# A change to a kernel

A Trainium2 kernel in Tile. Each change is traced through the code before it is run; then its result is given, and at the end why.

## The inputs

From the reference program:

~~~python
D_MODEL = 1024
BATCH = 1
SEQ = 256
DEPTH = 2
CTX_LEN = 256
GRID_W = 64
N_MIXERS = 4
Q_BLOCK = 128
ROPE_THETA = 10000.0
NORM_EPS = 1e-6
N_MOD = 9
D_FF = 2816
NEG_INF = -1e30
DA_QK_DIM = 64
DA_HEADS = D_MODEL // (2 * DA_QK_DIM)
DA_V_DIM = 2 * DA_QK_DIM
DA_QKV = 2 * DA_HEADS * 2 * DA_QK_DIM + DA_HEADS * DA_V_DIM
GA_HEAD_DIM = 128
GA_HEADS = D_MODEL // GA_HEAD_DIM
GA_KV_HEADS = 2
MLA_HEADS = 16
MLA_Q_RANK = 256
MLA_KV_RANK = 128
MLA_NOPE_DIM = 64
MLA_ROPE_DIM = 32
MLA_V_DIM = 64
SWA_HEAD_DIM = 64
SWA_HEADS = D_MODEL // SWA_HEAD_DIM
SWA_KV_HEADS = 2
WINDOW = 128
BAND = Q_BLOCK + 2 * WINDOW
DEPTH_2 = 1
HEAD_DIM = 64
DSA_GROUPS = ((128, 1), (512, 4), (2048, 16))
DSA_HEADS_PER_GROUP = 4
DSA_HEADS = DSA_HEADS_PER_GROUP * len(DSA_GROUPS)
MOBA_HEADS = 8
MOBA_BLOCK = 256
MOBA_TOPK = 3
MOBA_Q_CHUNK = 64
D_FF_2 = ((8 * D_MODEL // 3 + 127) // 128) * 128
DSA_WIDTH = DSA_HEADS * HEAD_DIM
MOBA_WIDTH = MOBA_HEADS * HEAD_DIM
EPS = 1e-6
NEG = -1e30
def setup_inputs(seed=0):
    out = dict(first_inputs(seed))
    for name, value in second_inputs(seed + 1).items():
        if name != "x":
            out[name + "_2"] = value
    return out
def setup_inputs(seed=0):
    import zlib
    import numpy as np
    out = dict(_drawn_inputs(seed))
    spreads = {}
    factors = {'da_subln': 4.321,
     'ga_q_norm': 8.0,
     'ga_k_norm': 8.0,
     'norm_ffn1_2': 8.0,
     'norm_mix_2': 8.0,
     'norm_ffn2_2': 23.447,
     'norm_final_2': 8.123}
    for name, (base, spread) in spreads.items():
        noise = np.random.default_rng([zlib.crc32(name.encode()), seed]).standard_normal(out[name].shape)
        drawn = base * np.exp(spread * noise) if base else spread * noise
        out[name] = __import__('jax').numpy.asarray(drawn.astype(out[name].dtype))
    for name, factor in factors.items():
        out[name] = (out[name] * factor).astype(out[name].dtype)
    return out
~~~

## The kernel

This version passes the check below. Parts that the changes do not touch are left out, as marked.

~~~python
from contextlib import ExitStack
import concourse.bass as bass
import concourse.tile as tile
from concourse import mybir
from concourse._compat import with_exitstack
F32 = mybir.dt.float32
F32R = mybir.dt.float32r
AF = mybir.ActivationFunctionType
ALU = mybir.AluOpType
AX = mybir.AxisListType
P = 128
D = 1024
KB = D // P
S = 256
DFF = 2816
# ... lines 16 to 35 stand in the diff
    pass
class Order:
    def __init__(self):
        self.todo = []
    def add(self, due, fn):
        self.todo.append((due, len(self.todo), fn))
# ... lines 42 to 44 left out
    def issue(self):
        for _, _, fn in sorted(self.todo, key=lambda x: x[:2]):
            fn()
class Kern:
    def __init__(self, ctx, tc, a):
        self.tc = tc
        self.nc = tc.nc
        self.a = a
        ep = lambda **kw: ctx.enter_context(tc.tile_pool(**kw))
        self.cp = ep(name="cp", bufs=1)
        self.rawp = ep(name="rawp", bufs=N_RAW)
        self.wsp = ep(name="wsp", bufs=N_WS)
        self.scrp = ep(name="scrp", bufs=N_SCR)
        self.sm = ep(name="sm", bufs=8)
        self.ar = ep(name="ar", bufs=N_ARENA)
        self.psp = ep(name="psp", bufs=8, space=bass.MemoryType.PSUM)
        self.dp = ep(name="dp", bufs=1, space=bass.MemoryType.DRAM)
        self.n = 0
        self.grow = {}
        self.rows_due = []
    def nm(self, s):
        self.n += 1
        return f"{s}{self.n}"
    def ps(self):
        return self.psp.tile([P, 512], F32, tag="ps", name=self.nm("ps"))
    def unit(self, shape, dt=F32):
        return self.ar.tile(shape, dt, tag="u", name=self.nm("u"))
    def scr(self, shape):
# ... lines 73 to 80 stand in the diff
    def split_scaled(self, hi, lo, src, scale):
        self.nc.scalar.activation(hi, src, AF.Copy, scale=scale)
        self.nc.vector.scalar_tensor_tensor(lo, src, scale, hi.bitcast(F32), ALU.mult, ALU.subtract)
    def mm3(self, out, lhi, llo, rhi, rlo, start, stop):
        mm = self.nc.tensor.matmul
        mm(out, lhi, rhi, start=start, stop=False)
        mm(out, lhi, rlo, start=False, stop=False)
        mm(out, llo, rhi, start=False, stop=stop)
    def wdma(self, src, shape):
        raw = self.rawp.tile(shape, F32, tag="raw", name=self.nm("raw"))
        self.nc.sync.dma_start(raw, src)
        return raw
    def wsplit(self, raw, arena=False):
        shape = raw.shape
        if arena:
            hi, lo = self.unit(shape, F32R), self.unit(shape, F32R)
        else:
            hi = self.wsp.tile(shape, F32R, tag="ws", name=self.nm("wh"))
            lo = self.wsp.tile(shape, F32R, tag="ws", name=self.nm("wl"))
        self.split(hi, lo, raw)
        return hi, lo
    def wload(self, src, shape, arena=False):
        return self.wsplit(self.wdma(src, shape), arena)
    def wdma256(self, w, c0):
        return [
            self.wdma(w[512 * x:512 * x + 512, c0:c0 + 256].rearrange("(k p) c -> p k c", p=P), [P, 4, 256])
            for x in range(2)
        ]
    def wcols(self, w, c0, nk=KB):
        return self.wload(w[:, c0:c0 + P].rearrange("(k p) c -> p k c", p=P), [P, nk, P])
    def wrows(self, w, k, arena=False):
        return self.wload(w[k * P:(k + 1) * P, :], [P, D], arena)
    def wpair(self, w, kp, c0, n=512, arena=False):
        return self.wload(
            w[kp * 256:(kp + 1) * 256, c0:c0 + n].rearrange("(k p) c -> p k c", p=P), [P, 2, n], arena
        )
    def setup(self):
        nc, a, cp = self.nc, self.a, self.cp
        self.ident = cp.tile([P, P], F32, name="ident")
        nc.sync.dma_start(self.ident, a["k_ident"])
        self.junk = cp.tile([P, 512], mybir.dt.bfloat16, name="junk")
        self.mhalf = cp.tile([P, 1], F32, name="mhalf")
# ... lines 123 to 126 left out
        pt = self.ps()
        nc.tensor.transpose(pt[:, 0:16], cc, self.ident[0:16, 0:16])
        self.sc = cp.tile([P, KB, 32], F32, name="sc")
        nc.vector.memset(self.sc, 0.0)
        nc.scalar.activation(
            self.sc[:, :, 0:2], pt[:, 0:16].rearrange("p (s k) -> p k s", s=2), AF.Silu
        )
        self.adab = [self.cols(a["ada_b"][0].rearrange("(k p) -> k p", p=P), 72, "adab0")]
        self.ng = self.cols(a["norm_g"].rearrange("l n (k p) -> (l n k) p", p=P), 96, "ng")
        self.mods = [cp.tile([P, 72, 2], F32, name=f"mods{i}") for i in range(2)]
# ... lines 137 to 142 stand in the diff
        nc, a, cp = self.nc, self.a, self.cp
        self.adab.append(self.cols(a["ada_b"][1].rearrange("(k p) -> k p", p=P), 72, "adab1"))
        n2 = self.scr([24, P])
        for i, nme in enumerate(("norm_ffn1_2", "norm_mix_2", "norm_ffn2_2")):
            nc.scalar.dma_start(n2[8 * i:8 * i + 8, :], a[nme].rearrange("b (k p) -> (b k) p", p=P))
        self.n2 = self.cols(None, 24, "n2c", rows=n2)
    def cols(self, src, n, name, rows=None):
        nc = self.nc
        if rows is None:
            rows = self.scr([n, P])
            nc.scalar.dma_start(rows, src)
        pt = self.ps()
        nc.tensor.transpose(pt[:, 0:n], rows, self.ident[0:n, 0:n])
# ... lines 156 to 168 stand in the diff
                    for h in range(ng // 2)]
            for g in range(ng):
                nc.tensor.matmul(
                    pm[32 * g:32 * g + 32, :], self.sc[:, k, :], raws[g // 2][:, g % 2 * 512:g % 2 * 512 + 512],
                    start=k == 0, stop=k == KB - 1,
                )
            yield
        np_ = 32 * ng
        ms = self.scr([P, 512])
        nc.scalar.activation(ms[0:np_, :], pm[0:np_, :], AF.Copy)
        yield
        pt = self.ps().rearrange("p (b c) -> p b c", c=P)
# ... lines 181 to 188 stand in the diff
                self.adab[i][:, c0:c0 + n].rearrange("p (g b) -> p g b", b=4), ALU.add)
        for j in range(3):
            if 3 * j + 1 in (2 * gi, 2 * gi + 1):
                self.mod_a(i, j)
            if 3 * j + 2 in (2 * gi, 2 * gi + 1):
                self.mod_g(i, j)
                self.rows_due.append((i, j))
    def fill(self, n=1):
        while n and self.pending:
            if next(self.pending[0], self) is self:
                self.pending.pop(0)
            else:
                n -= 1
    def mod_a(self, i, j):
        for s in range(2):
            m = 3 * j + 1
            self.nc.vector.scalar_tensor_tensor(
                self.amod[i][:, j, s, :], self.mods[i][:, m * 8:m * 8 + 8, s], 1.0,
                self.ng[:, (6 * i + 2 * j) * 8:(6 * i + 2 * j) * 8 + 8], ALU.add, ALU.mult,
            )
    def mod_g(self, i, j):
        for s in range(2):
            m = 3 * j + 2
            self.nc.vector.scalar_tensor_tensor(
                self.gmod[i][:, j, s, :], self.mods[i][:, m * 8:m * 8 + 8, s],
                1.0 if j == 1 else 0.5,
                self.ng[:, (6 * i + 2 * j + 1) * 8:(6 * i + 2 * j + 1) * 8 + 8], ALU.mult, ALU.mult,
            )
    def gate_rows(self):
        nc = self.nc
        for i, j in self.rows_due:
            pt = self.ps()
            nc.tensor.transpose(pt[0:16, 0:P], self.gmod[i][:, j, :, :].rearrange("p s k -> p (s k)"), self.ident)
            rows = self.scr([16, P])
            nc.vector.tensor_copy(rows, pt[0:16, 0:P])
            self.grow[i, j] = self.dp.tile([2, D], F32, name=f"grow{i}{j}")
            nc.sync.dma_start(self.grow[i, j].rearrange("s (k p) -> (s k) p", p=P), rows)
        self.rows_due = []
    def spread(self, row):
        g = self.unit([P, D])
        self.nc.sync.dma_start(g, row.to_broadcast([P, D]))
# ... lines 230 to 240 left out
    def rstd_of(self, ss, n, width):
        nc = self.nc
        v = self.small(width)
        nc.vector.tensor_scalar(v, ss, 1.0 / n, EPS, ALU.mult, ALU.add)
        r = self.small(width)
        nc.gpsimd.tensor_tensor(r, v, self.mhalf[:, 0:1].to_broadcast([P, width]), ALU.pow)
        return r
    def gated(self, h, y, g, half):
        nc = self.nc
        st = Rec()
        st.yg = []
        def products(k):
            if k == 0:
                st.ss = self.small(2)
            t = self.scr([P, 512])
            nc.vector.tensor_tensor(t, y[k], g[:, k * 512:(k + 1) * 512], ALU.mult)
            self.half_squares(y[k], st.ss[:, k:k + 1])
            st.yg.append(t)
        def stat():
            st.r = self.rstd(st.ss)
        def add():
            for k in range(2):
                sl = slice(k * 512, (k + 1) * 512)
                nc.vector.scalar_tensor_tensor(h[:, sl], st.yg[k], st.r, h[:, sl], ALU.mult, ALU.add)
        return [(-half, lambda: products(0)), (0.0, lambda: products(1)), (TUNE['gs'], stat), (TUNE['ga'], add)], TUNE['gt'], 0.6
    def plain(self, h, y, half, w=0.5):
        def add(k):
            sl = slice(k * 512, (k + 1) * 512)
            self.nc.vector.scalar_tensor_tensor(h[:, sl], y[k], w, h[:, sl], ALU.mult, ALU.add)
        return [(-half, lambda: add(0)), (0.0, lambda: add(1))], TUNE['pt'], half
    def begin(self, lT, nk, nt, w, tail):
        c = Rec()
        c.lT, c.nk, c.nt, c.w, c.tail = lT, nk, nt, w, tail
        c.y = [None] * nt
        c.ws = {}
        c.done = set()
        return c
# ... lines 278 to 280 left out
    def piece(self, c, t, ks, halves=(0, 1)):
        if c.y[t] is None:
            c.y[t] = [self.ps(), self.ps()]
        for hf in halves:
            sl = slice(hf * 512, (hf + 1) * 512)
            for k in ks:
                hi, lo = c.ws[k]
                self.mm3(c.y[t][hf], c.lT.at(0, k, t * P, (t + 1) * P), c.lT.at(1, k, t * P, (t + 1) * P),
                         hi[:, sl], lo[:, sl], k == 0, k == c.nk - 1)
                c.done.add((t, k))
    def contract(self, c, residual, nxt):
        nk, nt, tail = c.nk, c.nt, c.tail
        for k0 in range(0, nk - tail, 2):
            if k0 not in c.ws:
                self.load_rows(c, (k0, k0 + 1))
            for t in range(nt):
                if (t, k0) not in c.done:
                    self.piece(c, t, (k0, k0 + 1))
        ks = range(nk - tail, nk)
        self.load_rows(c, ks, arena=True)
        o = Order()
        step = 0.216 * 6 * tail
        for t in range(nt):
            for hf in range(2):
                for n in range(0, tail, TUNE['fine']):
                    o.add(step * (t + hf / 2 + n / tail / 2),
                          lambda t=t, hf=hf, n=n: self.piece(c, t, ks[n:n + TUNE['fine']], (hf,)))
        done = []
        for t in range(nt):
            steps, took, half = residual(t, c.y[t], step / 2)
            o.steps(step * (t + 1) + 0.2, steps)
            done.append((step * (t + 1) + 0.2 + took, half))
        nxt.enter(o, done, step * nt)
        o.issue()
    def to_features(self, out_hi, out_lo, src, nb, scale=1.0):
        pt = self.ps().rearrange("p (b t) -> p b t", t=P)
# ... lines 317 to 319 left out
    def transposed_probs(self, pT, p, t, nk):
        pt = self.ps().rearrange("p (b t) -> p b t", t=P)
# ... lines 322 to 325 left out
    def pipeline(self, items, stages, lags):
        for step in range(len(items) + max(x for x in lags if x is not None)):
            for fn, lag in zip(stages, lags):
                if lag is None:
                    fn(step)
                elif 0 <= step - lag < len(items):
                    fn(items[step - lag])
class Phase:
    T = S
    def __init__(self, k):
        self.k = k
        self.nc = k.nc
        self.a = k.a
        self.nt = self.T // P
# ... lines 340 to 343 left out
    def stats(self, t, half=0.0):
        k, h = self.k, self.h[t]
        st = Rec()
        def squares(hf):
            if hf == 0:
                st.ss = k.small(2)
            k.half_squares(h[:, hf * 512:(hf + 1) * 512], st.ss[:, hf:hf + 1])
        def rstd():
            st.r = k.rstd(st.ss)
        def rows():
            self.xn[t] = k.unit([P, D])
# ... lines 355 to 358 left out
    def turn(self, tiles, blocks):
# ... lines 360 to 367 left out
        c0 = tiles[0] * P
        for q, b in enumerate(blocks):
            hi, lo = self.xT.at(0, b, c0, c0 + w), self.xT.at(1, b, c0, c0 + w)
            if B is None:
                k.split_scaled(hi, lo, pt[:, q, :], A[:, b:b + 1])
            else:
                f = k.scr([P, w])
                nc.scalar.activation(f, pt[:, q, :], AF.Identity, scale=A[:, b:b + 1], bias=B[:, b:b + 1])
                nc.vector.tensor_copy(hi, f)
                nc.vector.tensor_tensor(lo, f, hi.bitcast(F32), ALU.subtract)
    def enter(self, o, done, t_end):
        self.xT = self.k.asplit(KB, self.T)
        self.xn = [None] * self.nt
        ready = []
        for t in range(self.nt):
# ... lines 383 to 385 left out
        self.go = max(t_end, ready[self.nt // 2 - 1] + (TUNE['t0'] + 3 * TUNE['tsp'] + 0.1 if self.T == 512 else TUNE['th'] + .1))
        self.ready = ready
        if self.T == 512:
            for s in range(2):
                for kk in range(4):
                    o.add(ready[2 * s + 1] + TUNE[('t0', 't1')[s]] + TUNE['tsp'] * kk,
                          lambda s=s, kk=kk: self.turn((2 * s, 2 * s + 1), (2 * kk, 2 * kk + 1)))
        else:
            for t in range(2):
                for kk in range(2):
                    o.add(ready[t] + TUNE['th'] * kk, lambda t=t, kk=kk: self.turn((t,), range(4 * kk, 4 * kk + 4)))
# ... lines 397 to 399 left out
    def columns(self, p, w, t0, t1):
        hi, lo = w
        for b in range(KB):
            self.k.mm3(p[:, t0:t1], hi[:, b, :], lo[:, b, :],
                       self.xT.at(0, b, t0, t1), self.xT.at(1, b, t0, t1), b == 0, b == KB - 1)
    def tokens(self, pp, w, kp, tiles, n=512):
        hi, lo = w
        for t in tiles:
            for q in range(2):
                b = 2 * kp + q
                self.k.mm3(pp[t][:, 0:n], self.xT.at(0, b, t * P, (t + 1) * P), self.xT.at(1, b, t * P, (t + 1) * P),
                           hi[:, q, :], lo[:, q, :], b == 0, b == KB - 1)
class Modulated(Phase):
    def __init__(self, k, i, j):
        self.i, self.j = i, j
        super().__init__(k)
    def scale(self, s):
        return self.k.amod[self.i][:, self.j, s, :]
    def bias(self, s):
        m = 3 * self.j
        return self.k.mods[self.i][:, m * 8:m * 8 + 8, s]
    def gates(self):
        self.k.gate_rows()
        self.g = [self.k.spread(self.k.grow[self.i, self.j][s:s + 1, :]) for s in range(self.nout // 2)]
    def residual(self, t, y, half):
        return self.k.gated(self.h[t], y, self.g[t // 2], half)
class Ffn:
    def next_pair(self, q, jp):
        k = self.k
        w, c0 = (self.wg, self.wu)[q]
        self.w[q] = [k.wsplit(x) for x in k.wdma256(w, c0 + jp * 256)]
        self.p[q] = [k.ps(), k.ps()]
    def lead(self, o, t_end):
        if self.T == S:
            return self.lead_tokens(o, t_end)
        k = self.k
        self.begun = S
        self.w = [None, None]
        self.p = [[None, None] for _ in range(2)]
        def dma(q):
            if q == 0:
                self.raw = [None, None]
            w, c0 = (self.wg, self.wu)[q]
            self.raw[q] = k.wdma256(w, c0)
        def split(q):
            self.w[q] = [k.wsplit(x) for x in self.raw[q]]
            self.p[q] = [k.ps(), k.ps()]
        for q in range(2):
            o.add(t_end + TUNE['wd'] + q, lambda q=q: dma(q))
            o.add(t_end + TUNE['wx'] + 4 * q, lambda q=q: split(q))
            for c in range(2):
                o.add(self.go + 5.2 * q + 2.6 * c, lambda q=q, c=c: self.half(q, c, 0, S))
    def lead_tokens(self, o, t_end):
        k = self.k
        self.w, self.p = [None, None], [[None, None] for _ in range(2)]
        self.tw, raw, self.tok = {}, {}, {}
        parts = [(0, 0), (0, 1), (1, 0)]
        def dma(jp, q):
            w, c0 = (self.wg, self.wu)[q]
            raw[jp, q] = k.wdma256(w, c0 + jp * 256)
        def split(jp, q):
            self.tw[jp, q] = [k.wsplit(x, arena=jp > 0) for x in raw[jp, q]]
        for n, (jp, q) in enumerate(parts):
            o.add(t_end + TUNE['ld'] + TUNE['lsp'] * n, lambda jp=jp, q=q: dma(jp, q))
            o.add(t_end + TUNE['ld'] + 1 + TUNE['lsp'] * n, lambda jp=jp, q=q: split(jp, q))
            for t in range(2):
                at = (self.go, self.ready[1] + TUNE['th'] + .1)[t]
                o.add(at + 2.6 * n, lambda jp=jp, q=q, t=t: self.token_half(jp, q, t))
    def token_half(self, jp, q, t):
        if q == 0:
            self.tok[jp, t] = self.k.ps()
        p = self.tok[jp, t][:, 256 * q:256 * q + 256]
        for b in range(KB):
            hi, lo = self.tw[jp, q][b // 4]
            self.k.mm3(p, self.xT.at(0, b, t * P, (t + 1) * P), self.xT.at(1, b, t * P, (t + 1) * P),
                       hi[:, b % 4, :], lo[:, b % 4, :], b == 0, b == KB - 1)
    def token_post(self, jp, t):
        k, nc = self.k, self.nc
        p = self.tok[jp, t]
        sg, hf = k.scr([P, 256]), k.scr([P, 256])
        nc.scalar.activation(sg, p[:, 0:256], AF.Silu)
        nc.vector.tensor_tensor(hf, sg, p[:, 256:512], ALU.mult)
        def turn():
            u, b0, sl = 2 * jp // 4, 2 * jp % 4, slice(t * P, (t + 1) * P)
            k.to_features(self.hT.hi[u][:, b0:b0 + 2, sl], self.hT.lo[u][:, b0:b0 + 2, sl], hf, 2)
        return turn
    def half(self, q, c, t0, t1):
        p = self.p[q][c]
        for b in range(KB):
            hi, lo = self.w[q][b // 4]
            cc = slice(c * P, (c + 1) * P)
            self.k.mm3(p[:, t0:t1], hi[:, b % 4, cc], lo[:, b % 4, cc],
                       self.xT.at(0, b, t0, t1), self.xT.at(1, b, t0, t1), b == 0, b == KB - 1)
    def post(self, j, pg, pu):
        k, T = self.k, self.T
        sg = k.scr([P, T])
        self.nc.scalar.activation(sg, pg[:, 0:T], AF.Silu)
        hf = k.scr([P, T])
        self.nc.vector.tensor_tensor(hf, sg, pu[:, 0:T], ALU.mult)
        k.split(self.hT.at(0, j), self.hT.at(1, j), hf)
# ... lines 500 to 506 stand in the diff
            first = 2
            self.begun = 0
            (w, c0) = self.wu
            self.tw[1, 1] = [k.wsplit(x) for x in k.wdma256(w, c0 + 256)]
            self.next_pair(0, first)
# ... lines 512 to 518 left out
            for t in range(2):
                late.append(self.token_post(1, t))
        for jp in range(first, NJ // 2):
            t0 = self.begun if jp == 0 else 0
            for q in range(2):
                p = self.p[q]
# ... lines 525 to 532 stand in the diff
                        self.post(2 * jp + c, pg[c], p[c])
# ... lines 534 to 539 stand in the diff
        k.contract(k.begin(self.hT, NJ, self.nt, self.wd, 4 if self.nt == 4 else 6), self.residual, nxt)
class ModFfn(Ffn, Modulated):
    fills = 0
    def __init__(self, k, i, j, T):
        self.T = T
        super().__init__(k, i, j)
        self.nout = self.nt
        w = self.a["ffn_w_in"][i, j // 2]
        self.wg, self.wu, self.wd = (w, 0), (w, DFF), self.a["ffn_w_out"][i, j // 2]
class FirstFfn(ModFfn):
    fills = 1
    def start(self):
        nc, k, a = self.nc, self.k, self.a
        self.begun = self.T
        self.xT = k.asplit(KB, self.T)
        self.xn = [None] * 4
        self.p = [[k.ps() for _ in range(2)] for _ in range(2)]
        self.w = [[None, None], [None, None]]
        self.h = [k.unit([P, D]) for _ in range(4)]
# ... lines 559 to 562 left out
        def dma_mod(b):
            mod.append([
                k.wdma(a["ada_w"][0, :, q * D + b * P:q * D + (b + 1) * P].rearrange("(k p) c -> p k c", p=P),
                       [P, KB, P]) for q in range(2)])
        def dma_w(x):
            w[x] = [k.wdma(src[512 * x:512 * x + 512, c0:c0 + 256].rearrange("(k p) c -> p k c", p=P), [P, 4, 256])
                    for src, c0 in (self.wg, self.wu)]
# ... lines 570 to 572 left out
        def mod_products(b):
            pm = k.ps()
            for kk in range(KB):
                for q in range(2):
                    g = 32 * (2 * (kk % 2) + q)
                    nc.tensor.matmul(pm[g:g + 32, 0:P], k.sc[:, kk, :], mod[b][q][:, kk, :],
                                     start=kk < 2, stop=kk >= KB - 2)
            ms = k.scr([P, P])
            nc.scalar.activation(ms, pm[:, 0:P], AF.Copy)
            return pm, ms
        def mod_columns(b, pm, ms):
            pc = pm[:, 256:260].rearrange("p (q s) -> p q s", q=2)
            nc.tensor.matmul(pc, ms, k.sel, start=True, stop=True)
            mv = k.mods[0].rearrange("p (m k) s -> p m k s", k=KB)[:, 0:2, b, :]
            bv = k.adab[0].rearrange("p (m k) -> p m k", k=KB)[:, 0:2, b:b + 1]
            nc.vector.tensor_tensor(mv, pc, bv.to_broadcast([P, 2, 2]), ALU.add)
            nc.vector.scalar_tensor_tensor(k.amod[0][:, 0, :, b], k.mods[0][:, KB + b, :], 1.0,
                                           k.ng[:, b:b + 1].to_broadcast([P, 2]), ALU.add, ALU.mult)
        def turn_in(b):
            pt = k.ps()
# ... lines 593 to 595 left out
        def modulate(b, pt):
# ... lines 597 to 601 left out
            hi, lo = self.xT.at(0, b), self.xT.at(1, b)
            nc.vector.tensor_copy(hi, f)
            nc.vector.tensor_tensor(lo, f, hi.bitcast(F32), ALU.subtract)
        def products(b, q):
            for c in range(2):
                hi, lo = self.w[q][b // 4]
# ... lines 608 to 620 left out
        for b in range(KB + 1):
            if b < KB:
                pm, ms = mod_products(b)
                nt = turn_in(b)
# ... lines 625 to 639 left out
class PlainFfn(Ffn, Phase):
    fills = 0
    def __init__(self, k, n, wg, wu, wd):
        super().__init__(k)
        self.n = n
        self.wg, self.wu, self.wd = (wg, 0), (wu, 0), wd
# ... lines 646 to 648 left out
    def residual(self, t, y, half):
        return self.k.plain(self.h[t], y, half)
class DiffAttention(Modulated):
    T = 512
# ... lines 653 to 689 left out
    def rope_in(self, r):
# ... lines 691 to 694 left out
        sc = 0.125 if r.part == 0 else 1.0
        k.split_scaled(r.dst[:, 0, S:512], r.dst[:, 1, S:512], r.p[:, S:512], sc)
    def rope_out(self, r):
# ... lines 698 to 703 left out
        sc = 0.125 if r.part == 0 else 1.0
        k.split_scaled(r.dst[:, 0, 0:S], r.dst[:, 1, 0:S], f, sc)
    def body(self, nxt):
# ... lines 707 to 752 left out
        def scores(it):
# ... lines 754 to 760 left out
            nm, den, r = k.small(2), k.small(2), k.small(2)
            for sb in range(2):
                pr = slice(64 * sb, 64 * sb + 64)
                sc = k.ps()
                tq, tk = slice(t * P, (t + 1) * P), slice(g.k0 * P, 512)
                k.mm3(sc[:, 0:w], q[pr, 0, tq], q[pr, 1, tq], kk[pr, 0, tk], kk[pr, 1, tk], True, True)
                nc.vector.tensor_reduce(nm[:, sb:sb + 1], sc[:, 0:w], AX.X, ALU.max, negate=True)
                nc.scalar.activation(e[:, sb, 0:w], sc[:, 0:w], AF.Exp,
                                     bias=nm[:, sb:sb + 1], accum_out=den[:, sb:sb + 1])
# ... lines 770 to 772 left out
            nc.vector.scalar_tensor_tensor(x, den[:, 0:1], self.nlam, r[:, 1:2], ALU.mult, ALU.mult)
            it.pm = k.scr([P, 512])
            nc.vector.scalar_tensor_tensor(it.pm[:, 0:w], e[:, 1, 0:w], x, e[:, 0, 0:w], ALU.mult, ALU.add)
        def turn(it):
            g = it.g
            if it.tt == 0:
                g.pT = [k.unit([P, 4, S], F32R) for _ in range(2)]
            k.transposed_probs(g.pT, it.pm, it.tt, g.nk)
        def values(it):
# ... lines 782 to 784 left out
            g.po = k.ps()
# ... lines 786 to 792 left out
        def square_sums(it):
# ... lines 794 to 800 left out
            nc.vector.tensor_tensor(v1, g.po[:, S:S + 2], g.r0, ALU.mult)
            nc.vector.tensor_tensor(v1, v1, g.r0, ALU.mult)
            rs = k.rstd_of(v1, P, 2)
            g.rs = k.small(2)
            nc.vector.tensor_tensor(g.rs, rs, g.r0, ALU.mult)
        def outs(it):
# ... lines 807 to 813 left out
                                    g.rs[:, tt:tt + 1].to_broadcast([P, P]), k.ident)
            nc.vector.tensor_tensor(of, of, g.po[:, S:2 * S], ALU.mult)
            c = slice(g.s * S, (g.s + 1) * S)
            k.split(self.oT.at(0, g.h)[:, c], self.oT.at(1, g.h)[:, c], of)
        def between(step):
            if late:
                late.pop(0)()
            if todo and (24 - len(todo)) * TUNE['ds'] <= step:
                todo.pop(0)()
            k.fill(1)
            for fn in ahead[step]:
                fn()
        c = k.begin(self.oT, 8, 4, a["da_w_out"][0], 4)
        ahead = [[] for _ in range(48)]
        for n, kk in enumerate(TUNE["dw"]):
            ahead[kk].append(lambda n=n: k.load_rows(c, (n,)))
        ahead[TUNE["dg"]].append(self.gates)
        for n, kk in enumerate(TUNE["dp"]):
            ahead[kk].append(lambda n=n: k.piece(c, 3 - n // 2, (2 * (n % 2), 2 * (n % 2) + 1)))
        k.pipeline(items, (scores, between, turn, values, square_sums, outs), (0, None, *TUNE['dl']))
        k.fill(99)
        for t in range(4):
            h[t] = k.unit([P, D])
            nc.sync.dma_start(h[t], hd[t])
        nxt.h = h
        k.contract(c, self.residual, nxt)
class GroupedAttention(Modulated):
    T = 512
    nout = 2
    def lead(self, o, t_end):
        k = self.k
        self.w = self.a["ga_w_in"][0]
        self.pq = [[None] * 2 for _ in range(2)]
        self.rope_tables(o, t_end)
        def piece(kp):
            if kp == 0:
                self.pq[0] = [k.ps() for _ in range(2)]
# ... lines 851 to 857 left out
    def rope_tables(self, o, t_end):
        nc, k, a = self.nc, self.k, self.a
        def load():
            self.rt = k.unit([P, 2, 2, P])
            nc.sync.dma_start(self.rt, a["k_rope128"])
            self.gn = k.unit([P, 2, P])
            nc.sync.dma_start(self.gn[:, 0, :], a["ga_q_norm"].to_broadcast([P, P]))
            nc.sync.dma_start(self.gn[:, 1, :], a["ga_k_norm"].to_broadcast([P, P]))
        def fold():
            rt, gn = self.rt, self.gn
            self.tabs = tabs = k.unit([P, 2, 2, 2, P])
            sw = lambda x: x.rearrange("p (e two) -> p e two", two=2)
            for qk in range(2):
                for t in range(2):
                    nc.vector.tensor_tensor(tabs[:, qk, t, 0, :], rt[:, t, 0, :], gn[:, qk, :], ALU.mult)
                    for par in range(2):
                        nc.vector.tensor_tensor(
                            sw(tabs[:, qk, t, 1, :])[:, :, par], sw(rt[:, t, 1, :])[:, :, par],
                            sw(gn[:, qk, :])[:, :, 1 - par], ALU.mult)
        self.fold = fold
        o.add(t_end - 8, load)
    def rope(self, dst, src, tabs, nh):
        nc, k = self.nc, self.k
        cs, sn = tabs
        t1, t2 = k.scr([P, nh * P]), k.scr([P, nh * P])
        v = lambda x: x.rearrange("p (h d) -> p h d", d=P)
        nc.vector.tensor_tensor(v(t1), v(src), cs[:, None, :].to_broadcast([P, nh, P]), ALU.mult)
        sw = lambda x: x.rearrange("p (h e two) -> p h e two", two=2, e=P // 2)
        s4 = sn.rearrange("p (e two) -> p e two", two=2)
        for par in range(2):
            nc.vector.tensor_tensor(
                sw(t2)[:, :, :, par], sw(src)[:, :, :, 1 - par],
                s4[:, None, :, par].to_broadcast([P, nh, P // 2]), ALU.mult,
            )
        nc.vector.tensor_tensor(dst, t1, t2, ALU.add)
    def heads(self, p, t, qk, nh):
# ... lines 894 to 904 left out
        else:
            nc.vector.tensor_tensor(tok.rearrange("p (h d) -> p h d", d=P), xn.rearrange("p (h d) -> p h d", d=P),
                                    self.gn[:, 1:2, :].to_broadcast([P, nh, P]), ALU.mult)
        return tok
    def body(self, nxt):
        nc, k, a = self.nc, self.k, self.a
        qT = k.asplit(8, S)
        kT = k.asplit(2, 512)
        v = [k.unit([P, 4, S], F32R) for _ in range(2)]
        def q_heads(c, t):
            tok = self.heads(self.pq[c][t], t, 0, 4)
            sl = slice(t * P, (t + 1) * P)
            return lambda: k.to_features(qT.hi[c][:, :, sl], qT.lo[c][:, :, sl], tok, 4, GA_SCALE)
        def k_heads(pp, t):
            tok = self.heads(pp[t], t, 1, 2)
            sl = slice(t * P, (t + 1) * P)
            return lambda: k.to_features(kT.hi[0][:, :, sl], kT.lo[0][:, :, sl], tok, 2)
# ... lines 922 to 926 left out
        for t in range(4):
            pk.append(k.ps())
# ... lines 929 to 936 left out
        self.pq[1] = [None, None]
        wq = [k.wpair(self.w, kp, 512) for kp in range(4)]
        self.pq[1][0] = k.ps()
        for kp in range(4):
            self.tokens(self.pq[1], wq[kp], kp, (0,))
            if kp in (1, 3) and todo:
                todo.pop(0)()
        while todo:
            todo.pop(0)()
        k.pending = [k.ada_group(1, 4)]
        more = [[] for _ in range(32)]
        turns = {}
        def late_piece(kp):
            if kp == 0:
                self.pq[1][1] = k.ps()
                turns[0] = q_heads(1, 0)
            self.tokens(self.pq[1], wq[kp], kp, (1,))
            if kp == 3:
                turns[1] = q_heads(1, 1)
        for kp in range(4):
            more[TUNE["gp"][kp]].append(lambda kp=kp: late_piece(kp))
        more[TUNE["q0"]].append(lambda: turns[0]())
        more[TUNE["q1"]].append(lambda: turns[1]())
        oT = k.asplit(8, S)
        c = k.begin(oT, 8, 2, a["ga_w_out"][0], 6)
        for step, fn in zip(TUNE["gw"], (lambda: k.load_rows(c, (0, 1)), self.gates,
                                         lambda: k.piece(c, 0, (0, 1)), lambda: k.piece(c, 1, (0, 1)))):
            more[step].append(fn)
# ... lines 965 to 972 left out
        def scores(it):
            g, t = it.g, it.t
            sc = k.ps()
            k.mm3(sc, qT.at(0, g.x, t * P, (t + 1) * P), qT.at(1, g.x, t * P, (t + 1) * P),
                  kT.at(0, g.kv), kT.at(1, g.kv), True, True)
            nm, den, r = k.small(1), k.small(1), k.small(1)
            nc.vector.tensor_reduce(nm, sc, AX.X, ALU.max, negate=True)
            it.e = k.unit([P, 512])
            nc.scalar.activation(it.e, sc, AF.Exp, bias=nm, accum_out=den)
            nc.vector.reciprocal(r, den)
            if t == 0:
                nc.scalar.activation(it.e, it.e, AF.Copy, scale=r)
            else:
                nc.vector.tensor_scalar(it.e, it.e, r, None, ALU.mult)
        def between(step):
            for fn in more[step]:
                fn()
            if step >= TUNE["gf"]:
                k.fill(1)
        def turn(it):
            g = it.g
            if it.t == 0:
                g.pT = [k.unit([P, 4, S], F32R) for _ in range(2)]
            k.transposed_probs(g.pT, it.e, it.t, 4)
        def values(it):
            g = it.g
            if it.t == 0:
                return
            po = k.ps()
            for b in range(4):
                k.mm3(po[:, 0:S], v[0][:, b, g.kv * P:(g.kv + 1) * P], v[1][:, b, g.kv * P:(g.kv + 1) * P],
                      g.pT[0][:, b, :], g.pT[1][:, b, :], b == 0, b == 3)
            k.split(oT.at(0, g.x), oT.at(1, g.x), po[:, 0:S])
        k.pipeline(items, (scores, between, turn, values), (0, None, TUNE['gl'], TUNE['gv']))
        k.fill(99)
        self.h = nxt.h = self.h[0:2]
        k.contract(c, self.residual, nxt)
class HybridMixer(Phase):
    def scale(self, s):
        return self.k.n2[:, 8:16]
    def residual(self, t, y, half):
        return self.k.plain(self.h[t], y, half, 0.5)
    def project(self, c0):
        p = self.k.ps()
        self.columns(p, self.k.wcols(self.w, c0), 0, S)
        return p[:, 0:S]
    def lead(self, o, t_end):
# ... lines 1020 to 1023 left out
        def load_pats():
            self.pats = [k.unit([P, 2, 2, S]) for _ in range(2)]
# ... lines 1026 to 1029 left out
        def values(t, kp):
            if kp == 0:
                self.pv[t] = k.ps()
            self.tokens(self.pv, wv[kp], kp, (t,))
        for kp in range(4):
            o.add(t_end + TUNE['hd'] + 2.6 * kp, lambda kp=kp: load(kp))
            for t in range(2):
                at = (self.go, self.ready[1] + TUNE['th'] + .1)[t]
                o.add(at + 1.3 * kp, lambda t=t, kp=kp: values(t, kp))
        o.add(t_end, load_pats)
    def attend(self, jobs, each):
        nc, k = self.nc, self.k
        items = []
        for oT, ob, heads in jobs:
            j = Rec()
            j.dst = (oT.at(0, ob), oT.at(1, ob))
            for hi, grp in enumerate(heads):
                hd = Rec()
                hd.j, hd.grp, hd.first, hd.last = j, grp, hi == 0, hi == len(heads) - 1
# ... lines 1049 to 1052 left out
        def scores(it):
            grp, t = it.hd.grp, it.t
            wd = (t + 1) * P
            it.e = e = k.unit([P, len(grp), S])
            for g, (qT, kT, pb, base, pat, slope, v) in enumerate(grp):
                pr = slice(base, base + 64)
                sc = k.ps()
                k.mm3(sc[:, 0:wd], qT.at(0, pb, t * P, (t + 1) * P)[pr, :], qT.at(1, pb, t * P, (t + 1) * P)[pr, :],
                      kT.at(0, pb, 0, wd)[pr, :], kT.at(1, pb, 0, wd)[pr, :], True, True)
                nc.vector.scalar_tensor_tensor(e[:, g, 0:wd], self.pats[pat // 2][:, pat % 2, t, 0:wd], slope,
                                               sc[:, 0:wd], ALU.mult, ALU.add)
            nm, den, r = k.small(1), k.small(1), k.small(1)
# ... lines 1065 to 1080 left out
        def values(it):
# ... lines 1082 to 1087 left out
            ng = len(hd.grp)
# ... lines 1089 to 1096 left out
    def body(self, nxt):
# ... lines 1098 to 1146 left out
        def up(wsrc, nk, y, x):
            hi, lo = k.wcols(wsrc, x * P, nk)
# ... lines 1149 to 1154 left out
        def gated_b(x):
            th = k.scr([P, S])
# ... lines 1157 to 1181 left out
        def merge(x):
            p = k.ps()
            hi, lo = wa[x // 4]
            cc = slice(x % 4 * P, (x % 4 + 1) * P)
            for b in range(2):
                k.mm3(p[:, 0:S], hi[:, b, cc], lo[:, b, cc], ya.at(0, b), ya.at(1, b), b == 0, b == 1)
            f = k.scr([P, S])
            nc.vector.scalar_tensor_tensor(f, ta[x // 4][:, x % 4, :], 1.0, p[:, 0:S], ALU.add, ALU.mult)
# ... lines 1190 to 1195 left out
        for t in range(2):
            h[t] = k.unit([P, D])
            nc.sync.dma_start(h[t], hd[t])
        nxt.h = h
        k.contract(c, self.residual, nxt)
class Final(Phase):
    def enter(self, o, done, t_end):
        nc, k, a = self.nc, self.k, self.a
        def load():
            self.g = k.unit([P, D])
            nc.sync.dma_start(self.g, a["norm_final_2"].rearrange("(b d) -> b d", b=1).to_broadcast([P, D]))
        o.add(t_end - 8, load)
        for t in range(2):
            st = Rec()
            def squares(hf, t=t, st=st):
                if hf == 0:
                    st.ss = k.small(2)
                k.half_squares(self.h[t][:, hf * 512:(hf + 1) * 512], st.ss[:, hf:hf + 1])
            def store(t=t, st=st):
                r = k.rstd(st.ss)
                x = k.unit([P, D])
                for hf in range(2):
                    sl = slice(hf * 512, (hf + 1) * 512)
                    nc.vector.scalar_tensor_tensor(x[:, sl], self.h[t][:, sl], r, self.g[:, sl], ALU.mult, ALU.mult)
# ... lines 1220 to 1222 left out
    def body(self, nxt):
        pass
def run(k):
    nc, a = k.nc, k.a
    k.setup()
    f0 = FirstFfn(k, 0, 0, 512)
    phases = [
        f0, DiffAttention(k, 0, 1), ModFfn(k, 0, 2, 512),
        ModFfn(k, 1, 0, 512), GroupedAttention(k, 1, 1), ModFfn(k, 1, 2, S),
        PlainFfn(k, 0, a["ffn1_gate_2"][0], a["ffn1_up_2"][0], a["ffn1_down_2"][0]),
        HybridMixer(k),
        PlainFfn(k, 2, a["ffn2_gate_2"][0], a["ffn2_up_2"][0], a["ffn2_down_2"][0]),
        Final(k),
# ... lines 1236 to 1249 stand in the diff
    run(Kern(ctx, tc, a))
def constants():
    import numpy as np
    f4 = np.float32
    def rope(rot, by_features=False):
        rows = S // 64
# ... lines 1256 to 1263 left out
        if by_features:
            swap = np.zeros((P, S), f4)
            swap[np.arange(P), np.arange(P) ^ 1] = 1.0
            return np.ascontiguousarray(
                np.stack([np.tile(cs.T, (2, 1)), np.tile(sn.T, (2, 1)), swap], axis=1))
# ... lines 1269 to 1310 left out
~~~

## The check

Each version is built for the chip and then run in the instruction-level simulator with its race detector on. The run must end, and the outputs must be finite and agree with the reference within bounds. A version can fail by a data race, a semaphore race, a deadlock, NaN or inf, wrong values, a read of memory that it has not written, or a refusal by the build. The simulator fills memory that was never written with NaN and refuses most reads of bytes that still belong to an earlier tile. Tile gives a tile its slot at its first write; tiles of one tag take their slots in the order in which the code first writes them, while other ready work may be reordered; a deadlock over slots is found when the kernel is built.

## Change 1, to the kernel above

~~~diff
--- before.py
+++ after.py
@@ -16,20 +16,27 @@
 NJ = DFF // P
 EPS = 1e-6
 GA_SCALE = 128.0 ** -0.5
-TUNE = dict(nda=4, fe=0, gs=1.6, ga=2.6, gt=3.9, sr=1.0, sw=1.8, st=2.8, t0=1.2, t1=0.0, tsp=0.6, go5=3.1, th=0.9, go2=1.9,
+TUNE = dict(av={0:[(0,1),(0,2),(0,3)],2:[(1,2),(1,3)]}, ad=[(0,4),(1,0),(1,1)], nda=4, fe=0, gs=1.6, ga=2.6, gt=3.9, sr=1.0, sw=1.8, st=2.8, t0=1.2, t1=0.0, tsp=0.6, go5=3.1, th=0.9, go2=1.9,
             pt=0.8, wd=-10, wx=-5, ld=-15, lsp=2.6, fine=2, gf=2, gp=[0, 1, 2, 3], q0=4, q1=7, gl=3, gv=6, gw=[12, 14, 19, 20], dl=[1, 2, 3, 4], dw=[23, 24, 25, 26], dp=[28, 30, 32, 33, 34, 35], dg=32, ds=1.13, hl=[1, 2], hx=20, hd=-13)
 N_RAW = 5
 N_WS = 8
 N_SCR = 6
 N_ARENA = 34
 class Split:
-    def __init__(self, pool, tag, name, nblk, width):
+    def __init__(self, pool, tag, name, nblk, width, lazy=False):
         self.width = width
         self.kpu = 1024 // width
         n = -(-nblk // self.kpu)
-        self.hi = [pool.tile([P, self.kpu, width], F32R, tag=tag, name=f"{name}_h{i}") for i in range(n)]
-        self.lo = [pool.tile([P, self.kpu, width], F32R, tag=tag, name=f"{name}_l{i}") for i in range(n)]
+        self.hi, self.lo = [None] * n, [None] * n
+        self.new = lambda c: pool.tile([P, self.kpu, width], F32R, tag=tag, name=f"{name}_{c}")
+        if not lazy:
+            for u in range(n):
+                self.make(u)
+    def make(self, u):
+        self.hi[u], self.lo[u] = self.new(f"h{u}"), self.new(f"l{u}")
     def at(self, which, k, c0=0, c1=None):
+        if self.hi[k // self.kpu] is None:
+            self.make(k // self.kpu)
         u = (self.hi if which == 0 else self.lo)[k // self.kpu]
         return u[:, k % self.kpu, c0:(self.width if c1 is None else c1)]
 class Rec:
@@ -73,8 +80,8 @@
         return self.scrp.tile(shape, F32, tag="scr", name=self.nm("scr"))
     def small(self, n):
         return self.sm.tile([P, n], F32, tag=f"sm{n}", name=self.nm("sm"))
-    def asplit(self, nblk, width):
-        return Split(self.ar, "u", self.nm("s"), nblk, width)
+    def asplit(self, nblk, width, lazy=False):
+        return Split(self.ar, "u", self.nm("s"), nblk, width, lazy)
     def split(self, hi, lo, src):
         self.nc.scalar.activation(hi, src, AF.Copy)
         self.nc.vector.tensor_tensor(lo, src, hi.bitcast(F32), ALU.subtract)
@@ -137,6 +144,10 @@
         self.amod = [cp.tile([P, 3, 2, KB], F32, name=f"amod{i}") for i in range(2)]
         self.gmod = [cp.tile([P, 3, 2, KB], F32, name=f"gmod{i}") for i in range(2)]
         self.sel = cp.tile([P, 2, 2], F32, name="sel")
+        self.ones = cp.tile([P, 2, 32], F32, name="ones")
+        nc.vector.memset(self.ones, 0.0)
+        for s in range(2):
+            nc.vector.memset(self.ones[:, s, s:s + 1], 1.0)
         iv = self.ident.rearrange("p (h q r) -> p h q r", h=2, q=2)
         nc.vector.tensor_tensor(self.sel, iv[:, 0, :, 0:2], iv[:, 1, :, 0:2], ALU.add)
     def setup_late(self):
@@ -156,13 +167,36 @@
         t = self.cp.tile([P, n], F32, name=name)
         nc.vector.tensor_copy(t, pt[:, 0:n])
         return t
-    def ada_group(self, i, gi):
+    def ada_group(self, i, gi, vector=False):
         nc = self.nc
         w = self.a["ada_w"][i]
         ng = 4 if gi < 4 else 2
-        pm = self.ps()
-        for k in range(KB):
-            c0 = gi * 2048
+        c0 = gi * 2048
+        if vector:
+            acc = [[self.unit([P, D]) for _ in range(ng // 2)] for _ in range(2)]
+            for k in range(KB):
+                if k == 2:
+                    self.gate_rows()
+                for h in range(ng // 2):
+                    raw = self.wdma(w[k * P:(k + 1) * P, c0 + h * 1024:c0 + h * 1024 + 1024], [P, D])
+                    for s in range(2):
+                        x = self.sc[:, k, s:s + 1]
+                        if k == 0:
+                            nc.vector.tensor_scalar(acc[s][h], raw, x, None, ALU.mult)
+                        else:
+                            nc.vector.scalar_tensor_tensor(acc[s][h], raw, x, acc[s][h], ALU.mult, ALU.add)
+                    yield
+            pm = self.ps()
+            for s in range(2):
+                for g in range(ng):
+                    nc.tensor.matmul(
+                        pm[32 * g:32 * g + 32, :], self.ones[:, s, :], acc[s][g // 2][:, g % 2 * 512:g % 2 * 512 + 512],
+                        start=s == 0, stop=s == 1,
+                    )
+            del acc
+        else:
+            pm = self.ps()
+        for k in range(0 if vector else KB):
             if k == 2:
                 self.gate_rows()
             raws = [self.wdma(w[k * P:(k + 1) * P, c0 + h * 1024:c0 + h * 1024 + 1024], [P, D])
@@ -181,8 +215,8 @@
         for b in range(4):
             nc.tensor.transpose(pt[:, b, 0:np_], ms[0:np_, b * P:(b + 1) * P], self.ident[0:np_, 0:np_])
         pt = pt[:, :, 0:np_].rearrange("p b (g r) -> p g b r", r=32)
+        n = 4 * ng
         c0 = 16 * gi
-        n = 4 * ng
         for s in range(2):
             nc.vector.tensor_tensor(
                 self.mods[i][:, c0:c0 + n, s].rearrange("p (g b) -> p g b", b=4), pt[:, :, :, s],
@@ -500,7 +534,7 @@
     def body(self, nxt):
         k, T = self.k, self.T
         k.table(AF.Silu)
-        self.hT = k.asplit(NJ, T)
+        self.hT = k.asplit(NJ, T, lazy=T == 512)
         first = 0
         late = []
         if T == S:
@@ -525,8 +559,8 @@
                 for c in range(2):
                     if t0 < T:
                         self.half(q, c, t0, T)
-                    if jp:
-                        k.fill(self.fills)
+                    if 0 < jp < 9:
+                        k.fill(1)
                     if late:
                         late.pop(0)()
                     if q:
@@ -534,6 +568,8 @@
                 pg = p
                 if jp + 1 < NJ // 2:
                     self.next_pair(q, jp + 1)
+            if jp == 8:
+                k.fill(99)
         nxt.h = self.h
         if self.gates:
             self.gates()
@@ -1236,14 +1272,12 @@
     ]
     f0.start()
     k.setup_late()
-    k.pending = [k.ada_group(0, gi) for gi in range(1, 5)]
+    groups = lambda l, v: [k.ada_group(i, gi, v) for i, gi in l]
     for n, ph in enumerate(phases):
-        if isinstance(ph, DiffAttention):
-            k.fill(99)
-            k.pending = [k.ada_group(1, gi) for gi in range(TUNE['nda'])]
-        if n == 2:
-            k.pending = [k.ada_group(1, gi) for gi in range(TUNE['nda'], 4)]
-            ph.fills = 1
+        if n in TUNE["av"]:
+            k.pending = groups(TUNE["av"][n], True)
+        if n == 1:
+            k.pending = groups(TUNE["ad"], False)
         ph.body(phases[n + 1] if n + 1 < len(phases) else None)
 @with_exitstack
 def tile_hybrid_stack(ctx: ExitStack, tc: tile.TileContext, a: dict):
~~~

### Trace

1. The hunks, in order.
- `TUNE` gains `av` and `ad`.
- `Split` creates its tiles one unit at a time through `make`, and `lazy=True` defers this to `at`. Arena tag `u`.
- `asplit` forwards `lazy`.
- `setup` adds `ones` [P,2,32] F32 in `cp` and memsets it.
- `ada_group` gains a vector path: four arena accumulators `acc`, DVE multiply-adds over `raw`, then eight matmuls into one `ps` bank. `c0 = gi * 2048` moves above the branch and `n` moves one line.
- `body` makes `hT` lazy when T is 512.
- Fills run as `if 0 < jp < 9: k.fill(1)`, with `fill(99)` after jp 8.
- `run` redistributes the groups over phases 0, 1 and 2.

2. `Split`. For NJ=22 and width 512, `kpu` is 2 and n is 11. `at(0, 0)` finds `hi[0]` None, so `make(0)` sets both hi and lo; `at(1, 0)` then finds them. Block 21 maps to u=10, the last index. Does anything index `hT.hi[u]` directly while it is lazy? `token_post` does, but `body` calls it only when `T == S`, where `lazy` is False. `contract` reads through `lT.at`. Eager splits now create h0, l0, h1, l1 rather than all hi first. Slots go by first write, so creation order decides nothing.

3. `ones`. It is zeroed, then column s of plane s is set to 1. `setup` runs before any group, and `nc` and `cp` are bound there. It costs 64·4 = 256 bytes per partition.

4. Space. Raw is 5·4096 = 20480, ws 8·4096 = 32768, scr 6·2048 = 12288 and arena 34·4096 = 139264, together 204800. Against about 208 KiB, about 8000 remain. Printed `cp` tiles: ident 512, junk 1024, mhalf 32 padded, sc 1024, adab 576, ng 384, mods 1152, amod 384, gmod 384, sel 32, n2 96, ones 256, which is 5856. `sm` is 8·32 = 256 per tag, so three tags give 768. The sum is 211424, leaving about 1400 bytes. Some `cp` tiles (the `nlam` family) are in lines left out, so the exact total cannot be formed. Only 256 bytes are new.

5. Vector arithmetic. At k=0 `tensor_scalar(acc[s][h], raw, x, None, ALU.mult)` writes every element of the accumulator, so k=1 reads written bytes. For k=1..7, `acc = raw*x + acc` is elementwise on identical patterns. `x = self.sc[:, k, s:s+1]` is an fp32 [P,1] scalar, and columns 0:2 of `sc` hold the SiLU values. Every operand starts at partition 0, so no two SBUF inputs lie in different quadrants.

6. The reduction. `lhsT = ones[:, s, :]` has M=32. Row 32g+s of pm receives the partition sum of `acc[s]`, and the other rows receive 0. The old path put the same sum there through `sc[:, k, :]`. Does `start=s == 0` on four groups in one bank clear a neighbour? By the Trainium skill's PSUM page, the clear covers the bank only over the 32-partition quadrants written, and each g owns one quadrant. For s=1, `start` is False, so it adds. The whole of pm[0:128, :] is written before the `ms` copy. Groups 1 to 3 all have ng=4.

7. The tail. `c0` is reassigned to `16 * gi` before `mods` is indexed. In the non-vector path the weight load still sees `gi * 2048`. With vector on, `range(0)` skips the loop. `gate_rows` is called once, at k=2, before the h loop.

8. Fill counts. `yield` sits in the h loop, so a vector group yields 16+1 = 17 times. Phase 0 has 51 yields. jp 1..8 give 8·4 = 32, and `fill(99)` takes the remaining 19. Phase 2 has 34: 32, then 2. Neither leaves a generator to be overwritten. Phase 1 has 3·9 = 27, closed by `k.fill(99)` after its pipeline. In the T=256 bodies and phase 3 `pending` is empty, so the fills do nothing.

9. Arena peak, the main suspicion: do 34 slots hold hT, xT, h and acc? Live are h 4 and xT 8 (four units each of hi and lo). After `post` at jp, hT holds 2(jp+1).
- jp=1: 12+4+4 = 20.
- jp=8, after both posts: 12+18+4 = 34, exactly full.
- jp=9 and 10 write four more hT units, after `fill(99)` has issued the reads of the last acc. That gives 12+22 = 34 again.

An eager hT was slotted at first write too; what keeps the sum legal is finishing before jp 9.

10. Group turnover at the full point. Phase 0 issues its third acc inside `fill(99)`, with 30 slots held by others. Its first `tensor_scalar` needs one tile of the second acc released, which needs the two of that group's eight matmuls that read it. Those need acc values already issued and one PSUM bank. At that time `next_pair` has asked for four banks for jp 9, but they are first written only after the fill; pm and pt come before them, the jp 8 banks being freed by already issued posts. The matmuls depend on nothing issued later, so no cycle forms.

11. Raw and ws slots. Before `fill(99)`, `next_pair` uses four raws and eight ws for jp 9. Those splits wait only for jp 8's `half` matmuls, already issued. The fill then takes one raw at a time, each freed by two DVE operations. Nothing waits backwards.

12. `gates` at the end of phase 0 spreads two units with 34 occupied. xT is last read at jp 10, so its eight slots are freed by instructions already issued.

13. Who writes the modulation before its readers? Group gi covers m=2gi and 2gi+1.
- Phase 0's gate needs m=2: group (0,1), in phase 0.
- Phase 1's entry needs m=3 and 4: (0,1) and (0,2), both finished before `contract`.
- Phase 1's gate needs m=5: (0,2).
- Phase 2's entry, inside phase 1's contract, needs m=6 and 7: (0,3).
- Phase 2's gate needs m=8: (0,4), in phase 1.
- Phase 3's entry needs layer 1's m=0 and 1: (1,0), phase 1; its gate needs m=2: (1,1).
- Phase 4 needs m=3,4,5: (1,1) and (1,2), the latter in phase 2.
- Phase 5 needs m=6,7: (1,3), phase 2; m=8: (1,4), still in `GroupedAttention`.

`adab[1]` is appended by `setup_late` before the loop. Each `gates` calls `gate_rows` first, so every `grow` entry exists when read.

14. Weighing. No fault was found on the printed lines. The riskiest new access is the first write of the accumulators in an arena that becomes exactly full at jp 8. `if jp == 8: k.fill(99)` closes it. What remains is the unseen part of the `cp` total and of phase 2's arena holdings. The forecast is that the build finds slots for every tile and the values match.

Verdict before the run: it passes the check (chance of passing: 86 in 100).

### Result

The version passed the check.

## Why change 1 passed

A near version deadlocked:

~~~text
DeadlockException: Deadlock detected!
Tile ps436_2803 (needed by I-2804, InstMatmult from kernel.py::192) is waiting for a slot of tag 'ps' of pool 'psp' (bufs=8); all of that tag's slots are held by ps360_2199, ps361_2200, ps362_2213, ps363_2214, ps364_2227, ps365_2228, ps366_2241, ps367_2242.
Tile wh555_3426 (needed by I-3428, InstActivation from kernel.py::86) is waiting for a slot of tag 'ws' of pool 'wsp' (bufs=8); all of that tag's slots are held by wh467_2951, wh474_2979, wh484_3012, wh503_3092, wl468_2952, wl475_2980, wl485_3013, wl504_3093.
[cut]
~~~

From that version to this one (the hunks that bear on the fault; 9 others are left out):

~~~diff
--- before.py
+++ after.py
@@ -322,5 +323,5 @@
                          hi[:, sl], lo[:, sl], k == 0, k == c.nk - 1)
                 c.done.add((t, k))
-    def contract(self, c, residual, nxt, fills=0):
+    def contract(self, c, residual, nxt):
         nk, nt, tail = c.nk, c.nt, c.tail
         for k0 in range(0, nk - tail, 2):
@@ -330,7 +331,4 @@
                 if (t, k0) not in c.done:
                     self.piece(c, t, (k0, k0 + 1))
-            self.fill(fills)
-        if fills:
-            self.fill(99)
         ks = range(nk - tail, nk)
         self.load_rows(c, ks, arena=True)
@@ -578,7 +574,5 @@
         if self.gates:
             self.gates()
-        k.pending = self.ada[1]
-        k.contract(k.begin(self.hT, NJ, self.nt, self.wd, 4 if self.nt == 4 else 6), self.residual, nxt,
-                   TUNE["cf"] if self.ada[1] else 0)
+        k.contract(k.begin(self.hT, NJ, self.nt, self.wd, 4 if self.nt == 4 else 6), self.residual, nxt)
 class ModFfn(Ffn, Modulated):
     fills = 0
@@ -1273,9 +1273,10 @@
     f0.start()
     k.setup_late()
-    dve = lambda *groups: [k.ada_group(i, gi, True) for i, gi in groups]
-    f0.ada = dve((0, 1), (0, 2)), dve((0, 3))
-    phases[2].ada = dve((0, 4), (1, 0)), dve((1, 1))
-    phases[3].ada = dve((1, 2), (1, 4)), dve((1, 3))
+    groups = lambda l, v: [k.ada_group(i, gi, v) for i, gi in l]
     for n, ph in enumerate(phases):
+        if n in TUNE["av"]:
+            k.pending = groups(TUNE["av"][n], True)
+        if n == 1:
+            k.pending = groups(TUNE["ad"], False)
         ph.body(phases[n + 1] if n + 1 < len(phases) else None)
 @with_exitstack
~~~

The place most likely to break was a filler group that needs a PSUM bank while `contract` runs. With `nt` = 4, `c.y[t] = [self.ps(), self.ps()]` takes all eight banks of tag `ps`. They come free only when `residual` reads them, after the tail matmuls.

In the near version `contract` ran `self.fill(fills)` in its `k0` loop, then `self.fill(99)`, over `self.ada[1]`. The message shows this: ps436 is the vector group's `pm`, needed by an InstMatmult, and the holders ps360 to ps367 come in four adjacent instruction pairs, which fits `c.y[0]` to `c.y[3]`. The pending matmul is coded ahead of the tail matmuls that would free a bank. What closes the cycle is likely the slot order of tag `scr`: the product tile through which `residual` reads `c.y` comes after the group's `ms`, which reads `pm`; the message is cut. The `ws` wait on wh555 is likely downstream.

Here `contract` has no fill. In phases 0 and 2, `if jp == 8: k.fill(99)` empties `pending` before jp 9's four banks are first written, and so before `contract`. `DiffAttention` and `GroupedAttention` call `k.fill(99)` before `contract`. The eight-bank limit comes from the code (`bufs=8`) and the message.

On a chip. No chip run of this version is shown, and a pass in the simulator leaves that open.

The trace in hindsight. Right forecast. Steps 8 and 10 decide it: 51 = 32 + 19 yields in phase 0 and 34 = 32 + 2 in phase 2, so no group is left for `contract`, and `pm` and `pt` are first written before jp 9's four banks, with the jp 8 banks freed by already issued posts. Recounted, the yields hold, as do the arena's 34 slots. The trace never names the eight banks of `c.y`, the limit that broke the near version; it ranks the arena as riskiest instead. Step 4's total rested on left-out `cp` tiles, and step 9's arena peak on unseen holdings in phase 2; the pass settles that both fit in the build.

To carry over. When work that takes a PSUM tile is interleaved into another loop, count the banks that loop already holds at each fill point and check that enough of the eight are left for the new tile, or that not all of the held ones are freed only by work coded later.
